# A change to a kernel

A Trainium2 kernel in raw Bass. Each change is traced through the code before it is run; then its result is given, and at the end why.

## The inputs

From the reference program:

~~~python
D_MODEL = 1024
BATCH = 1
SEQ = 512
DEPTH = 2
N_A_LAYERS = DEPTH // 2
N_B_LAYERS = DEPTH - N_A_LAYERS
HEAD_DIM = 64
RWKV_HEADS = D_MODEL // HEAD_DIM
D_DECAY_LORA = max(32, int(round(1.8 * D_MODEL ** 0.5 / 32)) * 32)
D_AAA_LORA = max(32, int(round(1.8 * D_MODEL ** 0.5 / 32)) * 32)
D_MV_LORA = max(32, int(round(1.3 * D_MODEL ** 0.5 / 32)) * 32)
D_GATE_LORA = max(32, int(round(0.6 * D_MODEL ** 0.8 / 32)) * 32)
GN_EPS = 64e-5
N_Q_HEADS = D_MODEL // HEAD_DIM
N_KV_HEADS = 2
GROUP = N_Q_HEADS // N_KV_HEADS
WINDOW = 128
BLOCK = WINDOW
FFN_DIM = 4 * D_MODEL
RMS_EPS = 1e-6
DEPTH_2 = 1
CTX_LEN = 256
GRID_W = 64
RET_W = D_MODEL // 2
RET_HEADS = 4
RET_HEAD_DIM = RET_W // RET_HEADS
FOURIER_W = D_MODEL - RET_W
FOURIER_GROUPS = 4
FOURIER_GROUP_DIM = FOURIER_W // FOURIER_GROUPS
MIX_W = RET_W + FOURIER_W
IN_W = 4 * RET_W + FOURIER_W
D_FF = ((8 * D_MODEL // 3 + 127) // 128) * 128
CONV_WIDTH = 3
CHUNK = 128
ROPE_BASE = 10000.0
NORM_EPS = 1e-6
def setup_inputs(seed=0):
    out = dict(first_inputs(seed))
    for name, value in second_inputs(seed + 1).items():
        if name != "x":
            out[name + "_2"] = value
    return out
def setup_inputs(seed=0):
    import zlib
    import numpy as np
    out = dict(_drawn_inputs(seed))
    spreads = {}
    factors = {'a_w1': 8.0,
     'a_w2': 8.0,
     'a_gn_g': 5.183,
     'a_gn_b': 4.317,
     'kv_norm': 8.0,
     'k_gain': 8.0,
     'b_q_gain': 8.0,
     'b_sinks': 96.64,
     'b_ada_2': 2.683,
     'g_mix_pre_2': 2.745,
     'g_mix_post_2': 17.422,
     'g_ffn_pre_2': 3.058,
     'g_ffn_post_2': 17.031,
     'conv_b_2': 25.625}
    for name, (base, spread) in spreads.items():
        noise = np.random.default_rng([zlib.crc32(name.encode()), seed]).standard_normal(out[name].shape)
        drawn = base * np.exp(spread * noise) if base else spread * noise
        out[name] = __import__('jax').numpy.asarray(drawn.astype(out[name].dtype))
    for name, factor in factors.items():
        out[name] = (out[name] * factor).astype(out[name].dtype)
    return out
~~~

## The kernel

This version passes the check below. Parts that the changes do not touch are left out, as marked.

~~~python
import math
from contextlib import ExitStack, contextmanager
import numpy as np
import concourse.bass as bass
from concourse import mybir
F32 = mybir.dt.float32
F32R = mybir.dt.float32r
ALU = mybir.AluOpType
ACT = mybir.ActivationFunctionType
AX = mybir.AxisListType
P = 128
C = 1024
CB = C // P
T = 512
TB = T // P
HEADS = 16
HD = 64
# ... lines 18 to 30 left out
COLS = {}
def _columns():
    at = 0
# ... lines 34 to 40 left out
        COLS[name] = at
        at += n
    return at
N_COLS = _columns()
# ... lines 45 to 49 left out
    for cb in range(CB):
# ... lines 51 to 53 left out
def constants():
    i = np.arange(P)
    t, s = i[:, None], i[None, :]
    sq = {
# ... lines 58 to 81 left out
    after = np.maximum(e, 0).astype(np.float32)
    before = np.maximum(-e, 0).astype(np.float32)
# ... lines 84 to 93 left out
    half = np.arange(T // 2, dtype=np.float64)
# ... lines 95 to 105 left out
        self.sem, self.name, self.book, self.n = sem, name, book, 0
        self.first, self.marks = 0, None
    def step(self, *marks):
        self.n += 1
        for m in marks:
            self.book[self.name, m] = self.n
            if self.marks is not None:
                self.marks.append(m)
        return 1
    def at(self, what, loop=None, ago=0):
        v = what if isinstance(what, int) else self.book[self.name, what] if "built" in self.book else self.book.get((self.name, what), 1)
        if loop is None:
            return v
        per = self.book.get((self.name, "per turn", loop.name), 1)
        return loop.i * per + (v - ago * per if (self.name, what) in self.book or isinstance(what, int) else 1)
# ... lines 121 to 135 left out
def program(nc, t, out, book):
    ctx = ExitStack()
    with ctx:
        KB = 1024
        base = 16640
        def at(name, kb, shape, dt=F32):
            return nc.alloc_sbuf_tensor_at(name, [P] + list(shape), dt, offset=base + int(kb * KB))
        slab = ctx.enter_context(nc.sbuf_tensor("slab", [P, (229368 - base) // 4 - 8], F32))
        vec = at("vec", 0, [N_COLS])
# ... lines 145 to 156 left out
        def sq(name):
            return sqs[:, SQ_AT[name] * P:(SQ_AT[name] + 1) * P]
        def col(name, j=0):
            return vec[:, COLS[name] + j:COLS[name] + j + 1]
        PB = [ctx.enter_context(nc.psum_tensor(f"bank{i}", [P, 512], F32)) for i in range(8)]
# ... lines 162 to 259 left out
        VT = [at(f"VT{n}", 56 + 2 * n, [CB, HD]) for n in range(4)]
# ... lines 261 to 263 left out
        SM = [at(f"SM{x}", 80 + 2 * x, [CB, HD]) for x in range(2)]
        TS = [at(f"TS{n}", 84 + 0.25 * n, [HD]) for n in range(4)]
        WB = [at(f"WB{n}", 85 + 0.25 * n, [HD]) for n in range(2)]
        UB = [at(f"UB{n}", 85.5 + 0.25 * n, [HD]) for n in range(2)]
# ... lines 268 to 270 left out
        hidh, hidl = lambda8("hidh", 96, F32R), lambda8("hidl", 112, F32R)
        HR = [at(f"HR{i}", 128 + 2 * i, [T]) for i in range(4)]
        HS = [at(f"HS{i}", 136 + 2 * i, [T]) for i in range(4)]
        SQ4 = [at(f"sq4_{i}", kb, [T]) for i, kb in enumerate((192, 194, 198, 200))]
        PART = {n: at(f"PART{n}", kb, [T]) for n, kb in (("mlp0", 142), ("kv", 142), ("mlp1", 142), ("lat", 174))}
        KD = [at(f"KD{j}", 166 + 2 * j, [T]) for j in range(2)]
        KF, VF = at("KF", 170, [T]), at("VF", 172, [T])
        KSQR, RKN = at("KSQR", 130, [T]), at("RKN", 132, [T])
        VK = at("VK", 140, [TB, P])
        QNI = at("QNI", 202, [T])
        QF = lambda8("QF", 144)
# ... lines 282 to 288 stand in the diff
        ADS = [at("ADS0", 168, [AC]), at("ADS1", 196, [AX_])]
        ROWS = at("ROWS", 202, [T])
        LG = at("LG", 15.4375, [8])
        WC = at("WC", 15.5, [2, 2, RH])
        CPOS = at("CPOS", 15.5625, [4])
        LT = [at(f"LT{i}", 15.625 + 0.0625 * i, [16]) for i in range(5)]
        GA, GAC, GP, GF, GFP = (small[:, 2 + 8 * i:10 + 8 * i] for i in range(5))
        CX = at("CX", 144, [CB, CTX])
        chh, chl = at("chh", 128, [CB, CTX], F32R), at("chl", 136, [CB, CTX], F32R)
        RC = at("RC", 152, [CTX])
        CT = [at(f"CT{i}", 153 + i, [CTX]) for i in range(2)]
# ... lines 300 to 341 left out
        class Pass:
            def __init__(self, g, q, name, loop, before, freed):
                self.q, self.name, self.loop, self.before, self.freed = q, name, loop, before, freed
                self.u0 = UF + 4 * g
                self.at = [slice((2 * g + j) * T, (2 * g + j + 1) * T) if loop is None else bass.ds(loop.i * (4 * T) + (2 * g + j) * T, T) for j in range(2)]
                self.blocks = slice(2 * g, 2 * g + 2) if loop is None else bass.ds(loop.i * 4 + 2 * g, 2)
# ... lines 348 to 364 left out
        def four(name):
            return sq(name).unsqueeze(1).to_broadcast([P, 4, P])
        def half_of(name, n):
            return sq(name)[:, n * HC:(n + 1) * HC]
        def every(ap):
            return ap.unsqueeze(1).to_broadcast([P, CB, HC])
# ... lines 371 to 386 left out
        def stats(p):
            return small[:, 2 + 16 * (p % 4):18 + 16 * (p % 4)]
        def rows_of(cb):
            return slice(32 * (cb % 4), 32 * (cb % 4) + 32)
# ... lines 391 to 396 left out
        def head(h):
            return slice(HD * h, HD * h + HD)
        def quad(ap):
            return ap.rearrange("p (a b) -> p a b", a=4)
        def chunk(c):
            return slice(c * P, (c + 1) * P)
# ... lines 403 to 522 left out
        def _(act):
# ... lines 524 to 541 left out
                    act.activation(SQT[kb % 2][:, :n], xb(kb), ACT.Square).then_inc(an.sem, an.step(("sq", name, kb)))
# ... lines 543 to 572 left out
                act.activation(xmh[v % NR][:], XM[v % NR][:], ACT.Copy).then_inc(am.sem, am.step(("hi", v)))
# ... lines 574 to 605 left out
                    act.wait_ge(lin.sem, lin.at(("bank", v // 8, m)))
# ... lines 607 to 623 left out
                    act.activation(E2[p][:, 4 * half:4 * half + 4, :], b, ACT.Exp, scale=LAM).then_inc(aprep.sem, aprep.step(("exp", x)))
# ... lines 625 to 679 left out
            act.activation(KNI[:], PB[7][:], ACT.Sqrt, scale=1.0 / HD, bias=small[:, 1:2]).then_inc(ag.sem, ag.step("root"))
            split_hi(UWO + 1)
            for cb in range(CB):
                act.wait_ge(dg.sem, dg.at(("o", cb)))
                act.activation(inh[:, cb, :], RT[:, cb, :], ACT.Copy).then_inc(ag.sem, ag.step(("hi", cb)))
                split_hi(UWO + 2 + cb)
            split_hi(UWO + 10)
            amlp, akv, aat = STEP["act_mlp"], STEP["act_kv"], STEP["act_att"]
# ... lines 688 to 695 left out
            def gained_hi(name, dst, gain, kb):
                act.activation(dst[:, kb, :], X[:, kb, :], ACT.Copy, scale=1.0 if gain is None else col(gain, kb)).then_inc(an.sem, an.step(("hi", name, kb)))
            def square_of(name, kb, block_):
                if kb >= 4:
                    act.wait_ge(pn.sem, pn.at(("sum", name, kb - 4)))
                act.activation(SQ4[kb % 4][:], block_, ACT.Square).then_inc(an.sem, an.step(("sq", name, kb)))
            def root_of(name, bank):
                act.wait_ge(pn.sem, pn.at(("sum", name, CB - 1)))
                act.activation(PART[name][:], bank[:], ACT.Copy).then_inc(an.sem, an.step(("part", name)))
# ... lines 705 to 715 left out
            def decay_rates():
                act.activation(LT[0][:], vec[:, COLS["c"]:COLS["c"] + 16], ACT.Sigmoid).then_inc(aad.sem, aad.step("sig"))
                act.wait_ge(dmo.sem, dmo.at("abs"))
                act.activation(LT[1][:, 0:8], LT[1][:, 0:8], ACT.Exp, scale=-1.0).then_inc(aad.sem, aad.step("eabs"))
                act.wait_ge(dmo.sem, dmo.at("cpos"))
                wc = WC[:].rearrange("p a b c -> p (a b c)")
                act.activation(wc, wc, ACT.Exp).then_inc(aad.sem, aad.step("wc"))
                act.activation(small[:, 94:95], small[:, 0:1], ACT.Sqrt).then_inc(aad.sem, aad.step())
            first_half = [(what, kb) for kb in range(4) for what in ("hi", "square")]
            inputs_first = first_half + [("hi", kb) for kb in range(4, CB)] + [("square", kb) for kb in range(4, CB)]
            squares_first = first_half + [("hi", 4), ("hi", 5)] + [("square", kb) for kb in range(4, CB)] + [("hi", 6), ("hi", 7)]
            def mlp(layer, u0, name, prev, last_unit):
# ... lines 728 to 730 left out
                def work(tag, u, lp):
                    nm = name + tag
                    split_run(*((u + 1, 7) if tag == "a" else (u, 8)), lp)
                    for m in range(CB):
                        act.wait_ge(dmlp.sem, dmlp.at(("r", nm, m), lp))
                        act.activation(hidh[:, m, :], HR[m % 4][:], ACT.Square).then_inc(amlp.sem, amlp.step(("hh", nm, m)))
                        if layer == 1 and m == 2:
                            act.wait_ge(pad.sem, pad.at(("rows", tag), lp))
                            act.activation(ROWS[:], PB[0][:], ACT.Copy).then_inc(aad.sem, aad.step(("rows", tag)))
# ... lines 740 to 751 left out
            dk, pkv, pa, da = STEP["dve_kv"], STEP["pe_kv"], STEP["pe_att"], STEP["dve_att"]
# ... lines 753 to 761 left out
            act.wait_ge(dk.sem, dk.at("kf"))
# ... lines 763 to 766 left out
            act.activation(VK[:].rearrange("p a b -> p (a b)"), PB[0][:], ACT.Copy).then_inc(akv.sem, akv.step("vk"))
            split_hi(UQ + 4)
            split_hi(UQ + 5)
            act.wait_ge(dk.sem, dk.at("kn"))
            act.dma_start(KD[0][HD:P, :], KD[0][0:HD, :]).then_inc(kdup, 16)
            act.dma_start(KD[1][0:HD, :], KD[1][HD:P, :]).then_inc(kdup, 16)
            split_hi(UQ + 6)
            def query_squares(half):
                for cb in range(4 * half, 4 * half + 4):
                    act.wait_ge(dk.sem, dk.at(("q", cb)))
# ... lines 777 to 788 left out
                split_hi(UBO + u)
            query_squares(1)
            query_root(1)
            NT = 32
            SPLIT_AT = {1: UBO + 3, 16: UBO + 4, 24: UBO + 5, 32: UBO + 6}
            for i in range(NT + 4):
                if 2 <= i < NT + 2:
                    k = i - 2
                    act.wait_ge(pa.sem, pa.at(("tr", k)))
                    if k >= 3:
                        act.wait_ge(pa.sem, pa.at(("pv", k - 3)))
# ... lines 800 to 809 stand in the diff
                        c = 2 * (i % 2) + par
# ... lines 811 to 819 stand in the diff
            split_hi(UBO + 7)
            split_run(UBO + 5, 3)
            def modulated_hi(name, dst, tmp, shift, n=T, only=range(CB)):
                for kb in only:
                    act.wait_ge(dad.sem, dad.at(("t", name, kb)))
                    act.activation(dst[:, kb, :n], tmp[kb % 2][:, :n], ACT.Identity, bias=shift(kb)).then_inc(aad.sem, aad.step(("hi", name, kb)))
            mlp(1, UM1, "mlp1", "bo", UBO + 7)
            for kb in range(CB):
                act.wait_ge(x_sum.sem, x_done("mlp1c", kb))
                square_of("lat", kb, X[:, kb, :])
                if kb == 3:
# ... lines 831 to 841 left out
            for tb in range(2):
                act.wait_ge(lin.sem, lin.at(("bank", "ctx", 2 * tb + 1)))
                for d in range(2):
                    for h in range(RH):
                        act.activation(KW[d][tb][:, h * P:(h + 1) * P], PB[2 * tb][:, h * P:(h + 1) * P], ACT.Copy, scale=WC[:, tb, d, h:h + 1]).then_inc(art.sem, art.step())
                act.activation(VC[tb][:], PB[2 * tb + 1][:], ACT.Copy).then_inc(art.sem, art.step(("kv", tb)))
# ... lines 848 to 850 left out
            for d in range(2):
                act.wait_ge(prt.sem, prt.at(("state", d)))
                act.activation(SFB[:, 4 * d:4 * d + 4, :].rearrange("p a b -> p (a b)"), PB[d][:], ACT.Copy).then_inc(art.sem, art.step(("state", d)))
            split_run(UIN + 1, 7)
            for half in range(2):
                act.wait_ge(drt.sem, drt.at(("qk", 4 * half + 3)))
                for a, b in ((slice(0, HD), slice(HD, P)), (slice(HD, P), slice(0, HD))):
# ... lines 858 to 860 left out
                act.wait_ge(lin.sem, lin.at(("bank", "g", m)))
# ... lines 862 to 865 left out
            def query_decays(h):
                for d in range(2):
                    act.activation(HE[h % 2][d][:], RAMP[:, d, :], ACT.Exp, scale=LG[:, 4 * d + h:4 * d + h + 1]).then_inc(art.sem, art.step(("xi", h, d)))
            act.wait_ge(in_t, 112)
            for h in range(RH):
                act.wait_ge(drt.sem, drt.at(("dm", h)))
                act.activation(DM[h][:], DM[h][:], ACT.Exp).then_inc(art.sem, art.step(("dm", h)))
# ... lines 873 to 876 left out
            for n, g in enumerate(FOLD_ORDER):
                act.wait_ge(lin.sem, lin.at(("bank", "f", g)))
# ... lines 879 to 882 left out
                act.activation(FT[n % 3][:], PB[g][:, T // 2:T], ACT.Copy).then_inc(af.sem, af.step(("half", g)))
            def ret_square(h):
                act.wait_ge(prt.sem, prt.at(("out", h)))
                act.activation(RSQ[:], PB[6][:], ACT.Square).then_inc(art.sem, art.step(("sq", h)))
# ... lines 887 to 889 left out
            def ret_hi(h):
                act.wait_ge(drt.sem, drt.at(("n", h)))
                act.activation(inh[:, h, :], RET[h % 2][:], ACT.Copy).then_inc(art.sem, art.step(("hi", h)))
            for g in range(RH):
                if g >= 1:
                    ret_square(g - 1)
                for j in range(2):
                    act.wait_ge(pf.sem, pf.at(("ab", g, j)))
                    act.activation(FAB[:, 2 * j:2 * j + 2, :].rearrange("p a b -> p (a b)"), PB[j][:], ACT.Copy).then_inc(af.sem, af.step(("ab", g, j)))
# ... lines 899 to 906 left out
                act.activation(inh[:, 4 + g, :].rearrange("p (b a) -> p a b", a=2), PB[2][:].rearrange("p (a b) -> p a b", a=2), ACT.Copy).then_inc(af.sem, af.step(("hi", g)))
# ... lines 908 to 913 left out
            def square_at(name, pos, block_):
# ... lines 915 to 917 left out
                act.activation(SQ4[pos % 4][:], block_, ACT.Square).then_inc(an.sem, an.step(("sq", name, kb)))
            def token_root(name, bank, columns):
                act.wait_ge(pn.sem, pn.at(("sum", name, STAT_ORDER[name][CB - 1])))
                act.activation(PARTS[:], bank[:], ACT.Copy).then_inc(an.sem, an.step(("part", name)))
# ... lines 922 to 925 left out
                act.wait_ge(lin.sem, lin.at(("bank", "mx", m)))
# ... lines 927 to 937 left out
            def gated(s):
# ... lines 939 to 944 left out
                        act.wait_ge(lin.sem, lin.at(("bank", name, q, 2 * j + hf), loop))
# ... lines 946 to 950 left out
                for j in range(2):
                    act.wait_ge(dff.sem, dff.at(("h", name, q, j), loop))
                    act.activation(GH[:, s.at[j]], HT[j][:], ACT.Copy).then_inc(affn.sem, affn.step(("hh", name, q, j)))
# ... lines 954 to 959 left out
                act.wait_ge(lin.sem, lin.at(("bank", "down", m)))
# ... lines 961 to 963 left out
        def _(dve):
# ... lines 965 to 1035 left out
                dve.wait_ge(pp.sem, pp.at(("bc", cb // 4)))
# ... lines 1037 to 1049 left out
                dve.wait_ge(aprep.sem, aprep.at(("exp", 2 * cb + 1)))
# ... lines 1051 to 1143 left out
                dve.wait_ge(pg.sem, pg.at(("bc", cb // 4)))
# ... lines 1145 to 1151 left out
                dve.wait_ge(ag.sem, ag.at(("hi", cb)))
# ... lines 1153 to 1166 left out
            dmlp, dk, da = STEP["dve_mlp"], STEP["dve_kv"], STEP["dve_att"]
            amlp, akv, aat, pkv = STEP["act_mlp"], STEP["act_kv"], STEP["act_att"], STEP["pe_kv"]
            dve.memset(small[:, 66:67], 64 * RMS_EPS).then_inc(dn.sem, dn.step("eps64"))
            dve.tensor_scalar(QG, vec[:, COLS["rise"]:COLS["rise"] + CB], col("q_gain"), None, ALU.mult).then_inc(dn.sem, dn.step())
            dve.tensor_scalar(SINKM, vec[:, COLS["sinks"]:COLS["sinks"] + HEADS], -1.0, None, ALU.mult).then_inc(dn.sem, dn.step("heads"))
# ... lines 1172 to 1176 left out
                    dve.wait_ge(lin.sem, lin.at(("bank", stage, m), loop))
# ... lines 1178 to 1183 left out
                    dve.wait_ge(an.sem, an.at(("hi", name, kb)))
# ... lines 1185 to 1192 left out
            def decay_rates():
# ... lines 1194 to 1205 left out
                dve.tensor_scalar(s_, e, 2.0, None, ALU.add).then_inc(dmo.sem, dmo.step())
                dve.wait_ge(dmo.sem, dmo.n)
                dve.reciprocal(s_, s_).then_inc(dmo.sem, dmo.step())
# ... lines 1209 to 1215 left out
                for n in range(8, 0, -1):
                    dve.scalar_tensor_tensor(e, e, 1.0 / (2 * n + 1), s2, ALU.add, ALU.mult).then_inc(dmo.sem, dmo.step())
                    dve.wait_ge(dmo.sem, dmo.n)
                dve.scalar_tensor_tensor(e, e, 1.0, s_, ALU.add, ALU.mult).then_inc(dmo.sem, dmo.step())
                dve.wait_ge(dmo.sem, dmo.n)
                dve.scalar_tensor_tensor(LG[:], e, -2.0, low, ALU.mult, ALU.subtract).then_inc(dmo.sem, dmo.step())
# ... lines 1222 to 1227 left out
            def mlp(layer, u0, name, at_end=None, follow=None):
# ... lines 1229 to 1232 left out
                def work(tag, u, lp):
                    nm = name + tag
                    def hidden_lo(m):
                        dve.wait_ge(amlp.sem, amlp.at(("hh", nm, m), lp))
                        dve.wait_ge(STEP["pool_mlp"].sem, STEP["pool_mlp"].at(("hs", nm, m), lp))
                        dve.tensor_tensor(hidl[:, m, :], HS[m % 4][:], hidh[:, m, :].bitcast(F32), ALU.subtract).then_inc(dmlp.sem, dmlp.step(("hl", nm, m)))
                    def modulation_sum(k):
                        past = {"a": 0, "b": 32, "c": 96}[tag] + 16 * (k // 4 + 1)
                        dve.wait_ge(in_mod[k % 4], past if lp is None else lp.i * 32 + past)
                        for v in range(2):
# ... lines 1243 to 1245 left out
                            else:
                                dve.wait_ge(dmo.sem, dmo.at(("sum", tag, v, k - 1), lp))
                                dve.scalar_tensor_tensor(acc, w, c_, acc, ALU.mult, ALU.add).then_inc(dmo.sem, dmo.step(("sum", tag, v, k), ("sum", tag, k)))
# ... lines 1249 to 1253 left out
                    for m in range(CB):
                        dve.wait_ge(lin.sem, lin.at(("bank", nm + "up", m), lp))
                        if m >= 4:
                            dve.wait_ge(amlp.sem, amlp.at(("hh", nm, m - 4), lp))
                            dve.wait_ge(STEP["pool_mlp"].sem, STEP["pool_mlp"].at(("hs", nm, m - 4), lp))
                        dve.scalar_tensor_tensor(HR[m % 4][:], PB[m][:], 0.0, RS[:], ALU.max, ALU.mult).then_inc(dmlp.sem, dmlp.step(("r", nm, m)))
                        if layer == 1 and m == 7:
                            dve.wait_ge(pad.sem, pad.at(("columns", tag), lp))
                            cols = PB[0][:, 0:16].rearrange("p (a b) -> p a b", b=4)
                            to = lambda n, at0: slice(at0 + n * {"a": 0, "c": 3}[tag], at0 + n * {"a": 0, "c": 3}[tag] + n) if lp is None else bass.ds(lp.i * n + n + at0, n)
                            dve.tensor_copy(adac[:, to(4, 0), :].rearrange("p b v -> p v b"), cols[:, 0:4:3, :]).then_inc(dmo.sem, dmo.step())
                            dve.tensor_copy(adac[:, to(8, 16), 0], PB[0][:, 4:12]).then_inc(dmo.sem, dmo.step(("columns", tag)))
# ... lines 1266 to 1273 left out
                    add_x(nm, lp, follow if tag == "c" else None)
# ... lines 1275 to 1284 left out
            pkv, pa = STEP["pe_kv"], STEP["pe_att"]
# ... lines 1286 to 1294 left out
            dve.wait_ge(lin.sem, lin.at(("bank", "kv", 0)))
            dve.tensor_tensor(KF[:], PB[1][:], RS[:], ALU.mult).then_inc(dk.sem, dk.step("kf"))
            dve.wait_ge(lin.sem, lin.at(("bank", "kv", 1)))
            dve.tensor_tensor(VF[:], PB[2][:], RS[:], ALU.mult).then_inc(dk.sem, dk.step("vf"))
            split_lo(UQ + 3)
            dve.wait_ge(akv.sem, akv.at("kroot"))
            dve.reciprocal(RKN[:], RKN[:]).then_inc(dk.sem, dk.step("krs"))
            dve.wait_ge(dk.sem, dk.at("krs"))
            for j in range(2):
                dve.scalar_tensor_tensor(KD[j][head(j), :], KF[head(j), :], col("k_gain")[head(j), :], RKN[head(j), :], ALU.mult, ALU.mult).then_inc(dk.sem, dk.step("kn"))
            split_lo(UQ + 4)
            split_lo(UQ + 5)
            def queries(half):
                for cb in range(4 * half, 4 * half + 4):
                    dve.wait_ge(lin.sem, lin.at(("bank", "q", cb)))
                    dve.tensor_tensor(QF[:, cb, :], PB[(4, 0)[half] + cb % 4][:], RS[:], ALU.mult).then_inc(dk.sem, dk.step(("q", cb)))
            def query_scales(half):
                dve.wait_ge(akv.sem, akv.at(("qroot", half)))
                dve.reciprocal(QNI[:], QNI[:]).then_inc(dk.sem, dk.step(("qni", half)))
            def query_normed(cb):
                dve.wait_ge(pkv.sem, pkv.at(("qbc", cb // 4)))
                dve.wait_ge(akv.sem, akv.at(("qsq", cb)))
                dve.scalar_tensor_tensor(QF[:, cb, :], QF[:, cb, :], QG[:, cb:cb + 1], PB[(4, 0)[cb // 4] + cb % 4][:], ALU.mult, ALU.mult).then_inc(dk.sem, dk.step(("qn", cb)))
# ... lines 1318 to 1325 left out
                query_normed(cb)
            queries(1)
            dve.wait_ge(in_c, 16 * 10)
            NT = 32
            SPLIT_AT = {2: UBO + 2, 3: UBO + 3, 17: UBO + 4, 25: UBO + 5, 33: UBO + 6}
            for i in range(NT + 5):
                if i < NT:
                    cb, n, p = i // 4, i % 4, i // 2
                    st = stats(p)
                    for par in range(2):
                        h, c = 2 * cb + par, 2 * (i % 2) + par
# ... lines 1337 to 1375 stand in the diff
            split_run(UBO + 5, 3)
            add_x("bo", follow=("mlp1", inh, inl, "ln_mlp1"))
            def modulations():
                b_ada = vec[:, COLS["b_ada"]:COLS["b_ada"] + 48]
                dve.wait_ge(dmo.sem, dmo.at(("columns", "c")))
                dve.tensor_tensor(adac[:, 0:16, :], adac[:, 0:16, :], b_ada[:, 0:16].unsqueeze(2).to_broadcast([P, 16, 2]), ALU.add).then_inc(dmo.sem, dmo.step())
                dve.tensor_tensor(adac[:, 16:48, 0], adac[:, 16:48, 0], b_ada[:, 16:48], ALU.add).then_inc(dmo.sem, dmo.step("mod"))
                dve.wait_ge(dmo.sem, dmo.n)
                dve.wait_ge(aad.sem, aad.at("wc"))
                dve.tensor_scalar(WC[:], WC[:], 1.0 / math.sqrt(P), None, ALU.mult).then_inc(dmo.sem, dmo.step("wcs"))
                gains = lambda name: vec[:, COLS[name]:COLS[name] + 8]
                dve.scalar_tensor_tensor(GAC, adac[:, 8:16, 1], 1.0, gains("g_mix_pre"), ALU.add, ALU.mult).then_inc(dmo.sem, dmo.step("gac"))
                dve.scalar_tensor_tensor(GA, adac[:, 8:16, 0], 1.0, gains("g_mix_pre"), ALU.add, ALU.mult).then_inc(dmo.sem, dmo.step())
                dve.tensor_tensor(GP, adac[:, 16:24, 0], gains("g_mix_post"), ALU.mult).then_inc(dmo.sem, dmo.step())
                dve.scalar_tensor_tensor(GF, adac[:, 32:40, 0], 1.0, gains("g_ffn_pre"), ALU.add, ALU.mult).then_inc(dmo.sem, dmo.step())
# ... lines 1391 to 1396 left out
            def modulated(name, src, gain, tmp, dst_h, dst_l, shift, n=T, scale=None, between=lambda kb: None):
                if scale is None:
                    dve.wait_ge(dn.sem, rstd(name, n))
                def lo(kb):
                    dve.wait_ge(aad.sem, aad.at(("hi", name, kb)))
                    dve.scalar_tensor_tensor(dst_l[:, kb, :n], tmp[kb % 2][:, :n], shift(kb), dst_h[:, kb, :n].bitcast(F32), ALU.add, ALU.subtract).then_inc(dad.sem, dad.step(("lo", name, kb)))
# ... lines 1403 to 1419 left out
            def distances(h):
# ... lines 1421 to 1423 left out
                dve.scalar_tensor_tensor(DM[h][:], BEF[:], LG[:, 4 + h:5 + h], DM[h][:], ALU.mult, ALU.add).then_inc(drt.sem, drt.step(("dm", h)))
            def rope(m):
# ... lines 1426 to 1431 left out
                dve.tensor_tensor(QK[:, m, :], QK[:, m, :], turned, ALU.add).then_inc(drt.sem, drt.step(("rope", m)))
# ... lines 1433 to 1437 left out
                dve.wait_ge(lin.sem, lin.at(("bank", "qk", m)))
# ... lines 1439 to 1444 left out
                dve.wait_ge(lin.sem, lin.at(("bank", "v", tb)))
# ... lines 1446 to 1450 left out
            def fold(g):
                dve.wait_ge(af.sem, af.at(("half", g)))
                first, second = PB[g][:, 0:T // 2], FT[FOLD_ORDER.index(g) % 3][:]
                dve.tensor_tensor(FQ[:, g, 0:T // 2], first, second, ALU.add).then_inc(drt.sem, drt.step())
                dve.tensor_tensor(FQ[:, g, T // 2:T], first, second, ALU.subtract).then_inc(drt.sem, drt.step(("fq", g)))
# ... lines 1456 to 1466 left out
            def ret_gated(h):
                dve.wait_ge(art.sem, art.at(("sq", h)))
                if h >= 2:
                    dve.wait_ge(art.sem, art.at(("hi", h - 2)))
                    dve.wait_ge(drt.sem, drt.at(("lo", h - 2)))
                dve.tensor_tensor(RET[h % 2][:], PB[6][:], GS[:, h, :], ALU.mult).then_inc(drt.sem, drt.step(("gated", h)))
            def ret_rstd(h):
                dve.wait_ge(art.sem, art.at(("root", h)))
                if h >= 1:
                    dve.wait_ge(prt.sem, prt.at(("bc", h - 1)))
                dve.reciprocal(RN[:, 1, :], RN[:, 0, :]).then_inc(drt.sem, drt.step(("rstd", h)))
            def ret_normed(h):
                dve.wait_ge(prt.sem, prt.at(("bc", h)))
                dve.wait_ge(drt.sem, drt.at(("gated", h)))
                dve.tensor_tensor(RET[h % 2][:], RET[h % 2][:], PB[7][:], ALU.mult).then_inc(drt.sem, drt.step(("n", h)))
            def ret_lo(h):
                dve.wait_ge(art.sem, art.at(("hi", h)))
                dve.tensor_tensor(inl[:, h, :], RET[h % 2][:], inh[:, h, :].bitcast(F32), ALU.subtract).then_inc(drt.sem, drt.step(("lo", h)))
            def fourier_lo(g):
                dve.wait_ge(af.sem, af.at(("hi", g)))
                pairs = lambda b: b[:, 4 + g, :].rearrange("p (b a) -> p a b", a=2)
                dve.tensor_tensor(pairs(inl), PB[2][:].rearrange("p (a b) -> p a b", a=2), pairs(inh).bitcast(F32), ALU.subtract).then_inc(df.sem, df.step(("lo", g)))
# ... lines 1489 to 1516 left out
                dve.wait_ge(an.sem, an.at(("sq", "mx", m)))
# ... lines 1518 to 1564 left out
                dve.wait_ge(an.sem, an.at(("sq", "fo", m)))
# ... lines 1566 to 1570 left out
        def _(pe):
# ... lines 1572 to 1650 left out
                mm.then_inc(pp.sem, pp.step(("bc", i)))
# ... lines 1652 to 1657 left out
                        pe.wait_ge(aprep.sem, aprep.at(("exp", x - 3)))
# ... lines 1659 to 1677 left out
                            lin.sem, lin.step(("bank", v // 8, m), ("turn", v), ("used", u)))
# ... lines 1679 to 1825 left out
                mm.then_inc(pg.sem, pg.step(("bc", i)))
            dmlp = STEP["dve_mlp"]
            def wide(u0, mh, ml, stage, loop=None, ready=None, free=None, zero=None, late=(), after=None, order=range(CB)):
                banks = [m for m in late if isinstance(m, int)]
                def block_(k, m):
# ... lines 1831 to 1835 left out
                    product(PB[m][:], u0 + k, chunk(m), mh[:, order[k], :], ml[:, order[k], :], k == 0, k == CB - 1).then_inc(
                        lin.sem, lin.step(("bank", stage, m), ("used", u0 + k)))
# ... lines 1838 to 1858 left out
            def mlp(layer, u0, name, prev):
                def rooted():
                    pe.wait_ge(STEP["act_norm"].sem, STEP["act_norm"].at(("root", name)))
                def work(tag, u, lp):
                    nm = name + tag
                    if tag == "a":
                        wide(u, inh, inl, nm + "up", lp, ready=(STEP["dve_norm"], ("lo", name)), free=(x_sum, lambda m: x_done(prev, m)),
                             late=(rooted, 0), after={(0, 7): lambda: sums4(name, PB[0], range(4)), (1, 7): lambda: sums4(name, PB[0], range(4, CB)),
                                                      (2, 4): lambda: total(name, PB[0])})
                    else:
                        wide(u, inh, inl, nm + "up", lp, free=(x_sum, lambda m: turn_before(x_sum, lambda g: ("x", name + g, m), tag, lp)))
                    evicted = (dmlp, lambda m: dmlp.at(("r", nm, m), lp))
                    if layer == 1:
                        pe.wait_ge(dmlp.sem, dmlp.at(("r", nm, 0), lp))
                        pe.wait_ge(dmo.sem, dmo.at(("sum", tag, CB - 1), lp))
                        for g in range(4):
                            part = ADS[0][:, g * T:g * T + T] if g < 3 else ADS[1][:]
                            mm = pe.matmul(PB[0][32 * g:32 * g + 32, :], sq("ones")[:, 0:32], part, start=True, stop=True)
                        mm.then_inc(pad.sem, pad.step(("rows", tag)))
                        def columns():
                            pe.wait_ge(aad.sem, aad.at(("rows", tag), lp))
                            for b in range(4):
                                mm = pe.matmul(PB[0][:, b:b + 13:4], ROWS[:, chunk(b)], sq("ident")[:, 0:P:32], start=True, stop=True)
                            mm.then_inc(pad.sem, pad.step(("columns", tag)))
                        wide(u + 8, hidh, hidl, nm, lp, ready=(dmlp, ("hl", nm)), free=evicted, zero=(dmo, ("columns", tag)), after={(0, 5): columns})
                    else:
                        wide(u + 8, hidh, hidl, nm, lp, ready=(dmlp, ("hl", nm)), free=evicted)
# ... lines 1886 to 1892 left out
            pkv, dk = STEP["pe_kv"], STEP["dve_kv"]
            for j in range(4):
                pe.wait_ge(w_lo, UKV + j + 1)
                for a in range(2):
# ... lines 1897 to 1900 left out
                    for m in range(2):
                        product(PB[1 + m][:], UKV + j, slice(a * 256 + m * P, a * 256 + (m + 1) * P), inh[:, kb, :], inl[:, kb, :], kb == 0, kb == 7).then_inc(
                            lin.sem, lin.step(("bank", "kv", m), ("used", UKV + j)))
                if j in (1, 2):
                    sums4("kv", PB[0], range(4 * j - 4, 4 * j))
            pa, aat, da, akv = STEP["pe_att"], STEP["act_att"], STEP["dve_att"], STEP["act_kv"]
            def half_block(stage, u0, bank, m, kb, mh, ml):
                c, u = kb % 2 * 512 + m % 4 * P, u0 + kb // 2
                product(PB[bank][:], u, slice(c, c + P), mh[:, kb, :], ml[:, kb, :], kb == 0, kb == CB - 1).then_inc(
                    lin.sem, lin.step(("bank", stage, m), ("used", u)))
            def key_value():
                pe.wait_ge(akv.sem, akv.at("ksq"))
                pe.matmul(PB[3][:], sq("blk64"), KSQR[:], start=True, stop=True).then_inc(pkv.sem, pkv.step("kmean"))
                pe.wait_ge(dk.sem, dk.at("vf"))
                pe.wait_ge(STEP["act_norm"].sem, STEP["act_norm"].at(("root", "kv")))
                for n in range(TB):
                    mm = pe.transpose(PB[0][:, chunk(n)], VF[:, chunk(n)], sq("ident"))
# ... lines 1918 to 1924 left out
            def query_spread(half):
                pe.wait_ge(dk.sem, dk.at(("qni", half)))
# ... lines 1927 to 1929 left out
            taken = {0: (akv, "vk"), 1: (dk, "kf"), 2: (dk, "vf"), 3: (akv, "kroot")}
# ... lines 1931 to 1943 left out
            pe.wait_ge(dk.sem, dk.at("kn"))
            NT = 32
            for i in range(NT + 4):
                if i < NT:
                    cb, n, kd = i // 4, i % 4, KD[i // 16]
                    if n == 0:
                        pe.wait_ge(dk.sem, dk.at(("qn", cb)))
                    if i == 0:
                        pe.wait_ge(dk.sem, dk.at(("qn", 1)))
                    for par in range(2):
                        if i >= 1:
                            pe.wait_ge(da.sem, da.at(("nm", i - 1, par)))
                    for z in range(2 if n == 0 else 1):
                        for par in range(2):
                            o = PB[4 + par][:, 0:256]
                            if n == 0:
                                mm = pe.matmul(o[:, z * P:(z + 1) * P], QF[head(par), cb, chunk(0)], kd[head(par), chunk(0)], start=True, stop=True)
                            else:
                                mm = pe.matmul(o, QF[head(par), cb, chunk(n)], kd[head(par), (n - 1) * P:(n + 1) * P], start=True, stop=True)
                    mm.then_inc(pa.sem, pa.step(("s", i)))
                if i == 1:
                    query_sums(1)
                if i == 4:
# ... lines 1967 to 1973 stand in the diff
                        pe.wait_ge(dk.sem, dk.at(("qn", 2)))
                    for j in range(4):
                        mm = pe.transpose(PB[6][:, chunk(j)], S1[k % 3][:, chunk(j)], sq("ident"))
                    mm.then_inc(pa.sem, pa.step(("tr", k)))
                if i >= 9 and i % 2 == 1:
                    kb, q = (i - 9) // 4, (i - 9) // 2 % 2
                    pe.wait_ge(w_lo, UBO + kb // 2 + 1)
                    pe.wait_ge(da.sem, da.at(("ol", 2 * kb + 1)))
                    for m in range(2 * q, 2 * q + 2):
                        if kb == 0:
                            pe.wait_ge(dk.sem, dk.at(("qn", 4 + m)))
# ... lines 1985 to 2007 stand in the diff
                for m in (4, 5):
                    if kb == 0:
                        pe.wait_ge(da.sem, da.at(freed[m]))
                    half_block("bo", UBO + 4, m, m, kb, hidh, hidl)
            pe.wait_ge(da.sem, da.at(("ol", 15)))
# ... lines 2013 to 2019 stand in the diff
                    half_block("bo", UBO + 4, m, m, kb, hidh, hidl)
            mlp(1, UM1, "mlp1", "bo")
            for k in range(CB):
                pe.wait_ge(dad.sem, dad.at(("lo", "ctx", k)))
                pe.wait_ge(w_lo, UCTX + k + 1)
                for tb in range(2):
                    for hf in range(2):
                        if k == 0:
                            pe.wait_ge(x_sum.sem, x_done("mlp1c", 2 * tb + hf))
                        token_product(PB[2 * tb + hf][:], UCTX + k, slice(512 * hf, 512 * hf + 512), chh[:, k, chunk(tb)], chl[:, k, chunk(tb)], k == 0, k == CB - 1).then_inc(
                            lin.sem, lin.step(("bank", "ctx", 2 * tb + hf), ("used", UCTX + k)))
# ... lines 2031 to 2036 left out
            def states():
                for tb in range(2):
                    pe.wait_ge(art.sem, art.at(("kv", tb)))
                for d in range(2):
                    for h in range(RH):
                        for tb in range(2):
                            mm = pe.matmul(PB[d][:, chunk(h)], KW[d][tb][:, chunk(h)], VC[tb][:, chunk(h)], start=tb == 0, stop=tb == 1)
# ... lines 2044 to 2049 left out
            for k in range(CB):
                pe.wait_ge(w_lo, UIN + 8 + k + 1)
                for tb in range(TB):
                    if k == 0:
                        pe.wait_ge(drt.sem, drt.at(("qk", tb)))
                    token_product(PB[tb][:], UIN + 8 + k, slice(0, 512), inh[:, k, chunk(tb)], inl[:, k, chunk(tb)], k == 0, k == CB - 1).then_inc(
                        lin.sem, lin.step(("bank", "v", tb)))
                for m in range(RH):
                    if k == 0:
                        pe.wait_ge(drt.sem, drt.at(("qk", 4 + m)))
                    product(PB[4 + m][:], UIN + 8 + k, slice(512 + m * P, 512 + (m + 1) * P), inh[:, k, :], inl[:, k, :], k == 0, k == CB - 1).then_inc(
                        lin.sem, lin.step(("bank", "g", m), ("used", UIN + 8 + k)))
            for j in range(4):
                pe.wait_ge(w_lo, UIN + 16 + j + 1)
                for a in range(2):
                    for g in range(4):
# ... lines 2066 to 2068 left out
                        product(PB[g][:], UIN + 16 + j, slice(a * 512 + g * P, a * 512 + (g + 1) * P), inh[:, kb, :], inl[:, kb, :], kb == 0, kb == 7).then_inc(
                            lin.sem, lin.step(("bank", "f", g), ("used", UIN + 16 + j)))
            def ret_scores(h, sb):
# ... lines 2072 to 2079 left out
                pe.matmul(PB[SCORE_BANK(h, sb)][:], QK[:, 4 + h, chunk(sb)], QK[:, h, :], start=True, stop=True).then_inc(prt.sem, prt.step(("s", h, sb)))
# ... lines 2081 to 2088 left out
            def tokens(g):
                if g == 0:
                    pe.wait_ge(drt.sem, drt.at(("fq", 2)))
                else:
                    pe.wait_ge(af.sem, af.at(("hi", g - 1)))
# ... lines 2094 to 2100 left out
            def inside(h, sb):
# ... lines 2102 to 2104 left out
                pe.matmul(PB[6][:], VL[:, sb, chunk(h)], PSC[sb][:], start=sb == 0, stop=False).then_inc(prt.sem, prt.step(("i", h, sb)))
# ... lines 2106 to 2110 left out
            def ret_sum(h):
                pe.wait_ge(art.sem, art.at(("sq", h)))
                if h >= 1:
                    pe.wait_ge(drt.sem, drt.at(("n", h - 1)))
                for tb in range(TB):
                    mm = pe.matmul(PB[7][:, tb:tb + 1], RSQ[:, chunk(tb)], sq("ones")[:, 0:1], start=True, stop=True)
                mm.then_inc(prt.sem, prt.step(("sum", h)))
            def ret_spread(h):
# ... lines 2119 to 2121 left out
                mm.then_inc(prt.sem, prt.step(("bc", h)))
# ... lines 2123 to 2139 left out
            def sums_round(name, bank, first, free=None):
                if free is not None:
                    pe.wait_ge(free[0].sem, free[0].at(free[1]))
                for pos in range(first, first + 4):
                    kb, g = STAT_ORDER[name][pos], pos % 4
                    pe.wait_ge(STEP["act_norm"].sem, STEP["act_norm"].at(("sq", name, kb)))
                    pe.matmul(bank[32 * g:32 * g + 32, :], sq("ones")[:, 0:32], SQ4[g][:], start=pos < 4, stop=pos >= 4).then_inc(pn.sem, pn.step(("sum", name, kb)))
# ... lines 2147 to 2177 left out
                                lin.sem, lin.step(("bank", s.name, s.q, m), ("used", s.u0 + k2)))
# ... lines 2179 to 2189 left out
                        lin.sem, lin.step(("bank", "down", m), ("used", UF + 44 + k)))
# ... lines 2191 to 2195 left out
        def _(pool):
# ... lines 2197 to 2222 left out
            def mlp(layer, name):
                def work(tag, lp):
                    nm = name + tag
# ... lines 2226 to 2301 left out
~~~

## The check

Each version is built for the chip and then run in the instruction-level simulator with its race detector on. The run must end, and the outputs must be finite and agree with the reference within bounds. A version can fail by a data race, a semaphore race, a deadlock, NaN or inf, wrong values, a read of memory that it has not written, or a refusal by the build. The simulator fills memory that was never written with NaN and refuses most reads of bytes that still belong to an earlier tile.

## Change 1, to the kernel above

~~~diff
--- before.py
+++ after.py
@@ -282,7 +282,8 @@
         BAND = at("BAND", 160, [3, 2 * P])
         S1 = [at(f"S1_{i}", 128 + 2 * i, [T]) for i in range(3)]
         PTR = [at(f"PTR{i}", 134 + 2 * i, [T]) for i in range(3)]
-        OR, TO = ([at(f"{n}{i}", kb + i, [T // 2]) for i in range(2)] for n, kb in (("OR", 142), ("TO", 174)))
+        def pair_half(p):
+            return slice(p % 2 * 256, p % 2 * 256 + 256)
         AC = 6 * C // 4
         ADW = [at(f"ADW{i}", 144 + 6 * i, [AC]) for i in range(4)]
         AX_ = 2 * C // 4
@@ -800,10 +801,8 @@
                     act.activation(PTR[k % 3][:], PB[6][:], ACT.Copy).then_inc(aat.sem, aat.step(("ptr", k)))
                 if i >= 5 and i % 2 == 1:
                     p = (i - 5) // 2
-                    act.wait_ge(pa.sem, pa.at(("bc", p)))
-                    if p >= 2:
-                        act.wait_ge(da.sem, da.at(("to", p - 2)))
-                    act.activation(OR[p % 2][:], PB[7][:, 0:256], ACT.Copy).then_inc(aat.sem, aat.step(("o", p)))
+                    act.wait_ge(pa.sem, pa.at(("pv", 2 * p + 1)))
+                    act.activation(hidh[:, p // 2, pair_half(p)], PB[7][:, pair_half(p)], ACT.Copy).then_inc(aat.sem, aat.step(("hi", p)))
                 if i < NT:
                     st = stats(i // 2)
                     for par in range(2):
@@ -811,9 +810,9 @@
                         act.wait_ge(da.sem, da.at(("nm", i, par)))
                         pb = S1[i % 3][:, par * 256:(par + 1) * 256]
                         act.activation(pb, pb, ACT.Exp, scale=-1.0, bias=st[:, c:c + 1], accum_out=st[:, 4 + c:5 + c]).then_inc(aat.sem, aat.step(*([("e", i)] if par else [])))
-                    if i % 2 == 1:
-                        act.wait_ge(da.sem, da.at(("sink", i // 2)))
-                        act.activation(st[:, 8:12], st[:, 8:12], ACT.Exp).then_inc(aat.sem, aat.step(("exp", i // 2)))
+                    c = 2 * (i % 2)
+                    act.wait_ge(da.sem, da.at(("sink", i)))
+                    act.activation(st[:, 8 + c:10 + c], st[:, 8 + c:10 + c], ACT.Exp).then_inc(aat.sem, aat.step(("exp", i)))
                 if i in SPLIT_AT:
                     split_hi(SPLIT_AT[i])
             act.activation(small[:, 94:95], small[:, 0:1], ACT.Sqrt).then_inc(aat.sem, aat.step())
@@ -1337,39 +1336,31 @@
                         dve.wait_ge(pa.sem, pa.at(("s", i)))
                         if i >= 3:
                             dve.wait_ge(pa.sem, pa.at(("tr", i - 3)))
-                        if p >= 4:
-                            dve.wait_ge(pa.sem, pa.at(("bc", p - 4)))
                         dve.tensor_tensor_reduce(S1[i % 3][:, par * 256:(par + 1) * 256], PB[4 + par][:, 0:256], BAND[:, 1 if n else 0, :],
                                                  -(2.0 ** (-8.0 * (h + 1) / HEADS)), SINKM[:, h:h + 1], ALU.add, ALU.min, st[:, c:c + 1]).then_inc(
                             da.sem, da.step(("nm", i, par)))
-                    if i % 2 == 1:
-                        dve.wait_ge(da.sem, da.at(("nm", i, 1)))
-                        both = vec[:, COLS["sinks"] + 2 * cb:COLS["sinks"] + 2 * cb + 2].unsqueeze(1).to_broadcast([P, 2, 2])
-                        dve.tensor_tensor(st[:, 8:12].rearrange("p (a b) -> p a b", a=2), st[:, 0:4].rearrange("p (a b) -> p a b", a=2), both, ALU.add).then_inc(da.sem, da.step(("sink", p)))
+                    c = 2 * (i % 2)
+                    dve.wait_ge(da.sem, da.at(("nm", i, 1)))
+                    dve.tensor_tensor(st[:, 8 + c:10 + c], st[:, c:c + 2], vec[:, COLS["sinks"] + 2 * cb:COLS["sinks"] + 2 * cb + 2], ALU.add).then_inc(da.sem, da.step(("sink", i)))
                 if i == 1:
                     query_scales(1)
                 if 5 <= i <= 8:
                     query_normed(i - 1)
-                if i % 2 == 0 and 2 <= i < NT + 2:
-                    p = (i - 2) // 2
-                    st = stats(p)
-                    dve.wait_ge(aat.sem, aat.at(("exp", p)))
-                    dve.tensor_tensor(st[:, 12:16], st[:, 4:8], st[:, 8:12], ALU.add).then_inc(da.sem, da.step(("den", p)))
-                    dve.wait_ge(da.sem, da.at(("den", p)))
-                    dve.reciprocal(st[:, 12:16], st[:, 12:16]).then_inc(da.sem, da.step(("rden", p)))
-                if i % 2 == 1 and i >= 5:
-                    p = (i - 5) // 2
-                    dve.wait_ge(aat.sem, aat.at(("o", p)))
-                    if p >= 2:
-                        dve.wait_ge(da.sem, da.at(("ol", p - 2)))
-                    dve.tensor_tensor(TO[p % 2][:], OR[p % 2][:], PB[7][:, 256:512], ALU.mult).then_inc(da.sem, da.step(("to", p)))
+                if 1 <= i < NT + 1:
+                    k = i - 1
+                    st, c = stats(k // 2), 2 * (k % 2)
+                    dve.wait_ge(aat.sem, aat.at(("exp", k)))
+                    dve.tensor_tensor(st[:, 12 + c:14 + c], st[:, 4 + c:6 + c], st[:, 8 + c:10 + c], ALU.add).then_inc(da.sem, da.step(("den", k)))
+                    dve.wait_ge(da.sem, da.at(("den", k)))
+                    dve.reciprocal(st[:, 12 + c:14 + c], st[:, 12 + c:14 + c]).then_inc(da.sem, da.step(("rden", k)))
+                    dve.wait_ge(da.sem, da.at(("rden", k)))
+                    for par in range(2):
+                        pb = S1[k % 3][:, par * 256:(par + 1) * 256]
+                        dve.tensor_scalar(pb, pb, st[:, 12 + c + par:13 + c + par], None, ALU.mult).then_inc(da.sem, da.step(("normed", k)))
                 if i % 2 == 0 and i >= 6:
                     p = (i - 6) // 2
-                    cs = slice(p % 2 * 256, p % 2 * 256 + 256)
-                    dve.wait_ge(da.sem, da.at(("to", p)))
-                    dve.tensor_copy(hidh[:, p // 2, cs], TO[p % 2][:]).then_inc(da.sem, da.step(("oh", p)))
-                    dve.wait_ge(da.sem, da.at(("oh", p)))
-                    dve.tensor_tensor(hidl[:, p // 2, cs], TO[p % 2][:], hidh[:, p // 2, cs].bitcast(F32), ALU.subtract).then_inc(da.sem, da.step(("ol", p)))
+                    dve.wait_ge(aat.sem, aat.at(("hi", p)))
+                    dve.tensor_tensor(hidl[:, p // 2, pair_half(p)], PB[7][:, pair_half(p)], hidh[:, p // 2, pair_half(p)].bitcast(F32), ALU.subtract).then_inc(da.sem, da.step(("ol", p)))
                 if i in SPLIT_AT:
                     split_lo(SPLIT_AT[i])
             split_lo(UBO + 7)
@@ -1967,7 +1958,7 @@
                     query_spread(1)
                 if 2 <= i < NT + 2:
                     k = i - 2
-                    pe.wait_ge(aat.sem, aat.at(("e", k)))
+                    pe.wait_ge(da.sem, da.at(("normed", k)))
                     if k >= 1:
                         pe.wait_ge(aat.sem, aat.at(("ptr", k - 1)))
                     else:
@@ -1985,23 +1976,16 @@
                         half_block("bo", UBO, m, m, kb, hidh, hidl)
                 if i >= 4 and i % 2 == 0:
                     p = (i - 4) // 2
-                    st = stats(p)
                     pe.wait_ge(aat.sem, aat.at(("ptr", 2 * p + 1)))
-                    pe.wait_ge(*((da.sem, da.at(("to", p - 1))) if p else (dk.sem, dk.at(("qn", 3)))))
+                    pe.wait_ge(*((da.sem, da.at(("ol", p - 2))) if p >= 2 else (dk.sem, dk.at(("qn", 3)))))
                     for k in (2 * p, 2 * p + 1):
                         cb, n = k // 4, k % 4
                         vs = slice(HD * (cb // 4), HD * (cb // 4) + HD)
                         for z in range(2 if n else 1):
                             for par in range(2):
                                 blk = n - 1 + z if n else 0
-                                mm = pe.matmul(PB[7][head(par), chunk(k % 2)], VK[:, blk, vs], PTR[k % 3][:, chunk(2 * par + (z if n else 1))], start=z == 0, stop=z == (1 if n else 0))
+                                mm = pe.matmul(PB[7][head(par), chunk(2 * (p % 2) + k % 2)], VK[:, blk, vs], PTR[k % 3][:, chunk(2 * par + (z if n else 1))], start=z == 0, stop=z == (1 if n else 0))
                         mm.then_inc(pa.sem, pa.step(("pv", k)))
-                    pe.wait_ge(da.sem, da.at(("rden", p)))
-                    for half in range(2):
-                        for par in range(2):
-                            c = 12 + 2 * half + par
-                            mm = pe.matmul(PB[7][head(par), 256 + half * P:256 + half * P + P], st[:, c:c + 1].to_broadcast([P, HD]), sq("ident"), start=True, stop=True)
-                    mm.then_inc(pa.sem, pa.step(("bc", p)))
             freed = {4: ("nm", NT - 1, 0), 5: ("nm", NT - 1, 1)}
             pe.wait_ge(w_lo, UBO + 5)
             for kb in range(2):
@@ -2013,7 +1997,6 @@
             for m in range(4):
                 half_block("bo", UBO, m, m, 7, hidh, hidl)
             pe.wait_ge(aat.sem, aat.at(("ptr", NT - 1)))
-            pe.wait_ge(da.sem, da.at(("to", 15)))
             for kb in range(CB):
                 pe.wait_ge(w_lo, UBO + 4 + kb // 2 + 1)
                 for m in range(4, CB) if kb >= 2 else (6, 7):
~~~

### Trace

**Step 1. The hunks.**
1. Layout: the buffers `OR` and `TO` go; `pair_half(p)` is new and gives columns 0..255 for even p, 256..511 for odd p.
2. ScalarE: the copy of `PB[7][:, 0:256]` to `OR` becomes a copy of `PB[7][:, pair_half(p)]` straight into `hidh`, step `("hi", p)`, after a wait on `("pv", 2p+1)`.
3. ScalarE: the sink `Exp` runs every i on `st[:, 8+c:10+c]`, not once per pair.
4. VectorE: the `("bc", p-4)` wait goes. Sinks, denominators and reciprocals become per tile. New `tensor_scalar` ops scale `S1` by the reciprocal, step `("normed", k)`. `TO` goes, and `hidl` is made from `PB[7]` minus `hidh`.
5. TensorE: the transpose waits on `("normed", k)` instead of `("e", k)`.
6. TensorE: pv writes `chunk(2*(p%2) + k%2)` of bank 7. Its wait becomes `("ol", p-2)` in place of `("to", p-1)`. The broadcast matmuls go.
7. TensorE: the wait on `("to", 15)` before the last `bo` blocks goes.

**Step 2. The statistics slots.** `stats(p)` has four slots of 16 columns. The removed wait protected columns 12:16 from reuse while TensorE read them. Who reads them now? Only the VectorE `tensor_scalar` ops.

At i=8 (p=4), `("nm", 8, 0)` writes column 0 of slot 0. VectorE had already waited on `("exp", 0)` at i=1. ScalarE issues `("e", 0)` before that exponential, so column 0 has been read as a bias. ScalarE's accumulator write to column 4 at i=8 waits on `("nm", 8, 0)`. That count lies beyond `("den", 0)`, so the old sum has been used. No hazard remains with `bc` gone.

**Step 3. The softmax chain at i=0, 7 and 31.** i=0: c=0. `("sink", 0)` adds columns 0:2 and the sinks of heads 0 and 1, after `("nm", 0, 1)`. ScalarE writes columns 4 and 5 as accumulators, waits on the sink, then exponentiates 8:10. At VectorE i=1, k=0, `den` waits on `("exp", 0)`, the reciprocal waits on `den`, and the scaling waits on `rden`. Each same-engine dependent pair has its semaphore.

i=7: c=2 in slot 3, with columns 2:4, 6:8, 10:12 and 14:16. i=31 is normalised at i=32, inside `i < NT + 1`.

`("normed", k)` is stepped twice, once per `par`. `step` overwrites `self.book[self.name, m] = self.n`, so the transpose's wait takes the later count and covers both halves. The scalar operand is `[P, 1]` FP32 in SBUF, which VectorE can take.

**Step 4. Reuse of `S1` and possible deadlock.** `nm(i)` waits on `tr(i-3)`, issued at TensorE iteration i-1. That transpose needs `normed(i-3)`, issued at VectorE iteration i-2. For i=3: `tr(0)` at TensorE i=2 needs `normed(0)` from VectorE i=1. No cycle there.

pv for pair p sits in TensorE iteration 2p+4 and needs `("ol", p-2)`, from VectorE iteration 2p+2, which needs `("hi", p-2)` from ScalarE iteration 2p+1. For p=2 those are 8, 6 and 5. `bo` with kb=0 at TensorE i=9 needs `("ol", 1)` from VectorE i=8, which needs `("hi", 1)` from ScalarE i=7. Every dependency points to an earlier iteration, so nothing waits on itself.

**Step 5. Values in bank 7.** Could `start=z == 0` on one half spoil the other half's sums? The Trainium skill's PSUM page says a first matmul clears the written-bits of the whole bank for its quadrants, but not the data. Within one tile the order is z=0 for both heads, on partitions 0..63 and 64..127, then z=1 for both. The pair's groups follow one another, so no accumulation stays open across another group's clear. Finished values keep their data.

Scaling the probabilities before the transpose is the same algebra as scaling the output. `hidh` is the rounded copy and `hidl` the remainder against the same PSUM values.

**Step 6. Who uses bank 7 at the same time?** Previously pv(p) waited on `("to", p-1)`, which followed ScalarE's `("o", p-1)`, so TensorE wrote only after both readers of the preceding pair were done. Now the wait is
`pe.wait_ge(*((da.sem, da.at(("ol", p - 2))) if p >= 2 else (dk.sem, dk.at(("qn", 3)))))`.

Take p=1, TensorE i=6. It waits on `("ptr", 3)` and on `("qn", 3)`, then writes columns 256..511 of `PB[7]`, partitions 0..127.

ScalarE at i=5 issues `("ptr", 3)` first (k=3), and only after it `("hi", 0)`, which reads `PB[7][:, 0:256]`. So `("ptr", 3)` releases TensorE just when ScalarE turns to bank 7.

Does another TensorE wait cover `("hi", 0)`? At i=6, `s(6)` waits on `("nm", 5, ·)`, and VectorE makes those from `s(5)` and `tr(2)`. `tr(4)` waits on `("normed", 4)` from VectorE i=5, which needs `("exp", 4)`, issued by ScalarE at i=4. It also waits on `("ptr", 3)`. All precede `("hi", 0)` on ScalarE. Nothing orders it against pv(2) and pv(3).

VectorE's read for `("ol", 0)` is at i=6, after `("hi", 0)`. It too has no order against pv(2) and pv(3).

**Step 7. Does the column split save it?** The byte ranges are disjoint: bytes 0..1023 against 1024..2047. But a PSUM bank is 2 KiB per partition, so both halves are one bank. The PSUM page states that two engines accessing one bank in one quadrant at once raise a collision even at disjoint columns, and that guards must go by bank and quadrant. All four quadrants overlap here: pv writes 0..63 and 64..127, and the readers take all 128.

A middle trip: p=8, TensorE i=20, waits on `("ol", 6)` and `("ptr", 17)`. ScalarE i=19 issues `("ptr", 17)`, then `("hi", 7)` on the other half. The same overlap. The last, p=15, waits on `("ol", 13)` while `("hi", 14)` and `("ol", 14)` are open.

**Step 8. Two readers.** `("hi", p+1)` on ScalarE waits only on pv, while VectorE may still be reading for `("ol", p)`. The same bank again, unordered.

**Step 9. The tail.** `m=7` writes `PB[7]` after `pe.wait_ge(da.sem, da.at(("ol", 15)))`, still present, and `("ol", 15)` follows `("hi", 15)`. The dropped `("to", 15)` wait is covered. Whether the left-out lines still name `OR` or `TO` is not visible.

**Step 10. Weighing.** Arithmetic, slots and progress hold. The fault is bank 7: the double buffer lives inside one bank, with TensorE's write unordered against ScalarE's and VectorE's reads from p=1 on. The release through `("ptr", 2p+1)` directly before `("hi", p-1)` makes overlap likely as well as permitted. The forecast is a data race of the PSUM bank kind. The remaining doubt is whether the detector judges by bank or by bytes.

Verdict before the run: it fails with a data race (chance of passing: 14 in 100).

### Result

The version failed with a data race.

~~~text
PsumBankConflict: PSUM bank conflict (core 0): PE WRITE(bank7) and the earlier Activation READ(bank7) both use PSUM bank 7, partitions 0-31, and nothing orders them: the earlier instruction is Activation instruction #738 and engine PE is only synchronized with Activation instructions through #737.
Prior Instruction I-2868 : ACT Activation wait:S[pe_att]>=10 out=[dt.float32r@hidh_172_set:[[4096, 128], [1, 256]]] in=[dt.float32@bank7_set:[[512, 128], [1, 256]], 0, 1, 0] func=ActivationFunctionType.Copy  update:S[act_att]++1
Current Instruction I-14727 :  PE Matmult wait:S[dve_kv]>=14 out=[dt.float32@bank7_set+256:[[512, 64], [1, 128]]] in=[dt.float32@PTR2_205_set:[[512, 128], [1, 128]], dt.float32@VK_196_set+128:[[512, 128], [1, 64]]] start_tensor_calc=True stop_tensor_calc=False tile_size=(128, 64) tile_position=(0, 0) 
~~~

## Trying a fix

Steps 6 and 7 found this: Activation #738 is `("hi", 0)` reading columns 0..255, PE writes columns 256..511, and PE knows only #737, `("ptr", 3)`. The repair must order pv(p) after both readers; `("ol", p - 1)` follows `("hi", p - 1)`. It also closes step 8.

~~~diff
--- before.py
+++ after.py
@@ -1978,5 +1978,5 @@
                     p = (i - 4) // 2
                     pe.wait_ge(aat.sem, aat.at(("ptr", 2 * p + 1)))
-                    pe.wait_ge(*((da.sem, da.at(("ol", p - 2))) if p >= 2 else (dk.sem, dk.at(("qn", 3)))))
+                    pe.wait_ge(*((da.sem, da.at(("ol", p - 1))) if p else (dk.sem, dk.at(("qn", 3)))))
                     for k in (2 * p, 2 * p + 1):
                         cb, n = k // 4, k % 4
~~~

TensorE now enters bank 7 only after both reads of the preceding pair, and `("hi", p)` follows `("ol", p - 1)` through pv. The new risk is a deadlock: pv at TensorE i=2p+4 needs VectorE's `ol` of the same i. That VectorE turn needs only `("s", i)`, issued before pv, and work of earlier turns, so no cycle shows. Left-out split waits and a fault that this one hid remain the doubt. Chance of passing: 88 in 100.

The patched version passed the check.

The run confirms that the wait on `("ol", p - 1)` orders bank 7; the patched version was not run on a chip. It cures the fault. It gives up the overlap of one pair's matmuls with the preceding pair's reads, while `pair_half` stays. "PE writes columns 256..511" is the pair's range: the named matmul writes 256..383.

## Why change 1 failed

The deciding rule is that engines must be kept apart by PSUM bank and quadrant, not by address. It is in the Trainium skill's PSUM page, and the detector applies it too. In the passing kernel `("to", p - 1)` protected these lines: it followed the ScalarE copy through `("o", p - 1)`. That page measures such collisions at disjoint columns as an error with wrong data, so on a chip the run would end with that error, and the colliding reads would mostly be wrong, if the two overlap in time (not run).

The trace in hindsight. The forecast was right. Steps 6 and 7 decided it and hold. Three side sentences are too wide, without changing the verdict. Step 2 names only the `tensor_scalar` ops as readers of columns 12:16, but the reciprocal reads them in place too, also on VectorE. Step 4 says that every dependency points to an earlier iteration, but `("nm", i, par)` waits on `("s", i)` of the same one; `("s", i)` itself needs only earlier turns, so this makes no cycle. Step 5 says that no accumulation stays open across another group's clear; for n >= 1 the group of the first head is open when the second head's first matmul clears its bits, and it is safe because the two heads lie in different quadrants. Step 8's second fault, `("hi", p+1)` against the read for `("ol", p)`, is gone in the patched version: pv for p+1 waits there on `("ol", p)`, and `("hi", p+1)` waits on that pv. The result settles step 10's doubt: the detector judges by bank and partitions, since the columns reported are disjoint. Step 9 left open whether unprinted lines name `OR` or `TO`; the patched version built and passed without them.

To carry over. When a change relaxes a wait around a PSUM bank, check that any two accesses of that bank by different engines, reads included, that share a 32-partition quadrant are still ordered; disjoint columns do not separate them, while another bank or another quadrant does.
